# A change to a kernel

A Trainium2 kernel in raw Bass. Each change is traced through the code before it is run; then its result is given, and at the end why.

## The inputs

From the reference program:

~~~python
D_MODEL = 1024
BATCH = 1
SEQ = 512
DEPTH = 2
GROUP_WIDTH = 256
MIX_WIDTH = 4 * GROUP_WIDTH
NORM_EPS = 1e-6
SSM_HEADS = 4
SSM_HEAD_DIM = 64
SSM_GROUPS = 2
SSM_STATE = 64
SSM_CONV = 4
SSM_CHUNK = 128
SSM_XBC = SSM_HEADS * SSM_HEAD_DIM + 2 * SSM_GROUPS * SSM_STATE
SSM_IN = GROUP_WIDTH + SSM_XBC + SSM_HEADS
LRU_BLOCKS = 4
LRU_BLOCK_DIM = 64
LRU_CONV = 4
LRU_C = 8.0
LRU_IN = 2 * GROUP_WIDTH
RWKV_HEADS = 4
RWKV_HEAD_DIM = 64
RWKV_DECAY_LORA = 64
RWKV_ICLR_LORA = 64
RWKV_GATE_LORA = 128
RWKV_GN_EPS = 64e-5
RWKV_IN = 3 * GROUP_WIDTH + RWKV_DECAY_LORA + RWKV_ICLR_LORA + RWKV_GATE_LORA
NSA_HEADS = 4
NSA_HEAD_DIM = 64
NSA_CMP_STRIDE = 16
NSA_CMP_LEN = 2 * NSA_CMP_STRIDE
NSA_CMP_HIDDEN = 256
NSA_SEL_BLOCK = 64
NSA_SEL_TOPN = 16
NSA_WINDOW = 512
NSA_Q_BLOCK = 128
NSA_FORCE = 1e4
NSA_IN = NSA_HEADS * NSA_HEAD_DIM + 6 * NSA_HEAD_DIM + 3 * NSA_HEADS
N_IN = SSM_IN + LRU_IN + RWKV_IN + NSA_IN
PEER_HEADS = 8
PEER_NKEYS = 128
PEER_KEY_DIM = 128
~~~

The reference program's inputs, by name, type and shape:

~~~text
x: float32 [1, 512, 1024]
mix_norm: float32 [2, 1024]
w_in: float32 [2, 1024, 2960]
w_out: float32 [2, 1024, 1024]
ssm_conv_w: float32 [2, 4, 512]
ssm_conv_b: float32 [2, 512]
ssm_dt_bias: float32 [2, 4]
ssm_a_log: float32 [2, 4]
ssm_d: float32 [2, 4]
ssm_norm: float32 [2, 256]
lru_conv_w: float32 [2, 4, 256]
lru_conv_b: float32 [2, 256]
lru_wa: float32 [2, 4, 64, 64]
lru_ba: float32 [2, 4, 64]
lru_wi: float32 [2, 4, 64, 64]
lru_bi: float32 [2, 4, 64]
lru_lambda: float32 [2, 256]
rwkv_mu: float32 [2, 1024]
rwkv_w0: float32 [2, 256]
rwkv_w2: float32 [2, 64, 256]
rwkv_a0: float32 [2, 256]
rwkv_a2: float32 [2, 64, 256]
rwkv_g2: float32 [2, 128, 256]
rwkv_kk: float32 [2, 256]
rwkv_ka: float32 [2, 256]
rwkv_rk: float32 [2, 4, 64]
rwkv_ln_w: float32 [2, 256]
rwkv_ln_b: float32 [2, 256]
nsa_cmp_pos: float32 [2, 2, 32, 64]
nsa_cmp_w1: float32 [2, 2, 2048, 256]
nsa_cmp_w2: float32 [2, 2, 256, 64]
ffn_norm: float32 [2, 1024]
peer_wq: float32 [2, 1024, 2048]
peer_keys: float32 [2, 8, 2, 128, 128]
peer_u: float32 [2, 16384, 1024]
peer_v: float32 [2, 16384, 1024]
final_norm: float32 [1024]
~~~

## The kernel

This version passes the check below. Parts that the changes do not touch are left out, as marked.

~~~python
import math
from contextlib import ExitStack, contextmanager
import numpy as np
import concourse.bass as bass
from concourse import mybir
F32 = mybir.dt.float32
F32R = mybir.dt.float32r
U32 = mybir.dt.uint32
ALU = mybir.AluOpType
ACT = mybir.ActivationFunctionType
AX = mybir.AxisListType
P = 128
SEQ = 512
DM = 1024
DEPTH = 2
TT = SEQ // P
# ... lines 17 to 22 left out
T_Q, T_CMP, T_KSKW, T_VSVW = 19, 21, 22, 23
N_COLS = 24
LEAD = 4
SLOTS = 4
VEC = {}
def _columns():
    at = 0
    for name, n in (("mix_norm", 8), ("ffn_norm", 8), ("ssm_cw", 16), ("ssm_cb", 4), ("ssm_norm", 2), ("ssm_d", 2),
# ... lines 31 to 33 left out
        VEC[name] = at
# ... lines 35 to 40 left out
def stage(nc, *names):
    with ExitStack() as held:
        sems = {n: held.enter_context(nc.semaphore(n)) for n in names}
        with nc.Block() as block:
            yield block, sems
        for s in sems.values():
            nc.sync.sem_clear(s)
        nc.all_engine_barrier()
def in_order(engine, done):
    count = [0]
    def step(instruction):
        count[0] += 1
# ... lines 53 to 60 stand in the diff
            step(nc.gpsimd.memset(k.ones[:, :], 1.0))
            def keep(out, src, pattern, base, mult, op=ALU.is_ge, fill=0.0):
                step(nc.gpsimd.affine_select(out=out, in_=src, compare_op=op, fill=fill, base=base,
                                             pattern=pattern, channel_multiplier=mult))
            one = k.ones[:, :]
            keep(k.ident[:, :], one, [[-1, P]], 0, 1, ALU.is_equal)
            keep(k.upper[:, :], one, [[1, P]], 0, -1)
# ... lines 68 to 71 left out
                o = one.rearrange("p (n w) -> p n w", w=b)
                keep(m, o, [[-b, P // b], [0, b]], 0, 1)
                keep(m, m, [[b, P // b], [0, b]], b - 1, -1)
            step(nc.gpsimd.memset(k.reset[:, :], 1.0))
            step(nc.gpsimd.memset(k.reset[:, :].rearrange("p (c w) -> p c w", w=32)[:, :, 0:1], 0.0))
            step(nc.gpsimd.iota(k.iota16[:, :], pattern=[[1, 16]], base=0, channel_multiplier=0,
                                allow_small_or_imprecise_dtypes=True))
# ... lines 79 to 122 stand in the diff
            dve.wait_ge(s["inverse"], 1)
            for t in range(TT):
                nc.vector.tensor_scalar(k.wide[:, t, :], k.h[:, t, :], k.stat[:, 12 + t:13 + t], None,
# ... lines 126 to 133 stand in the diff
            for b in range(DB):
                for t in range(TT):
                    last = nc.tensor.transpose(k.bank[b][:, t * P:(t + 1) * P], k.wide[:, t, b * P:(b + 1) * P],
                                               k.ident[:, :])
                last.then_inc(s["turned"], 1)
def three_products(nc, out, left, right, first, last):
    nc.tensor.matmul(out, left[0], right[0], start=first, stop=False)
    nc.tensor.matmul(out, left[0], right[1], start=False, stop=False)
    return nc.tensor.matmul(out, left[1], right[0], start=False, stop=last)
def project(nc, k, weights, layer_tile, n_tiles, out, lead, x_hi, x_lo, beside=None):
    per = SLOTS
    trips = n_tiles // per
    with ExitStack() as held:
        w_hi = held.enter_context(nc.sbuf_tensor(f"w_hi{n_tiles}", [P, 2, DM], F32R))
        w_lo = held.enter_context(nc.sbuf_tensor(f"w_lo{n_tiles}", [P, 2, DM], F32R))
        with stage(nc, "tile_done", "act_out", "dve_out", "hi_done", "lo_done", *[f"weights_in{u}" for u in range(per)],
                   *(beside.signals if beside else ())) as (block, s):
            loaded = [s[f"weights_in{u}"] for u in range(per)]
# ... lines 152 to 160 left out
            def _(sp):
                for u in range(per):
                    sp.sem_inc(loaded[u], 16)
                with sp.Fori(1, trips) as it:
                    for u in range(per):
                        sp.wait_ge(s["lo_done"], it * per + (u + 1 - per))
                        sp.dma_start(k.ring[:, u, :], weights[bass.ds(layer_tile + it * per + u, 1), :, :]
                                     .rearrange("a p c -> (a p) c")).then_inc(loaded[u], 16)
            @block.tensor
            def _(pe):
                def trip(it, last_trip):
                    for u in range(per):
                        pe.wait_ge(s["lo_done"], it * per + (u + 1))
                        pe.wait_ge(s["dve_out"] if u % 2 else s["act_out"], it * (per // 2) + (u // 2 + 1))
                        for b in range(DB):
                            c = slice(b * P, (b + 1) * P)
                            last = three_products(nc, k.bank[u][:, :], (w_hi[:, u % 2, c], w_lo[:, u % 2, c]),
                                                  (x_hi[:, b, :], x_lo[:, b, :]), b == 0, b == DB - 1)
                        last.then_inc(s["tile_done"], 1)
                if beside:
                    with pe.Fori(0, beside.GATES_BEFORE) as it:
                        trip(it, False)
                    beside.gate_products(pe, s)
                    trip(beside.GATES_BEFORE, False)
                    beside.turn_small(pe, s)
                    with pe.Fori(beside.GATES_BEFORE + 1, trips) as it:
# ... lines 187 to 189 left out
            def place(it, u):
                at = it * per + u
                at = slice(at, at + 1) if isinstance(it, int) else bass.ds(at, 1)
                return out[:, at, lead:lead + SEQ].rearrange("p a t -> p (a t)")
            @block.scalar
            def _(act):
                def hi(it, u):
                    act.wait_ge(loaded[u % per], it * 16 + 16 * (u // per + 1))
                    nc.scalar.copy(w_hi[:, u % 2, :], k.ring[:, u % per, :]).then_inc(s["hi_done"], 1)
                act.sem_inc(s["act_out"], per // 2)
                hi(0, 0)
                hi(0, 1)
                def trip(it, last_trip):
                    for u in range(per):
                        act.wait_ge(s["tile_done"], it * per + (u + 1))
                        if not (last_trip and u + 2 >= per):
                            hi(it, u + 2)
                        if u % 2 == 0:
                            nc.scalar.copy(place(it, u), k.bank[u][:, :]).then_inc(s["act_out"], 1)
                        if beside:
                            beside.scalar(act, s, it * per + u)
                trips_of(act, trip, beside is not None)
            @block.vector
            def _(dve):
                def low(it, u):
                    dve.wait_ge(s["hi_done"], it * per + (u + 1))
                    nc.vector.tensor_tensor(w_lo[:, u % 2, :], k.ring[:, u % per, :], w_hi[:, u % 2, :].bitcast(F32),
                                            ALU.subtract).then_inc(s["lo_done"], 1)
# ... lines 218 to 220 left out
                def trip(it, last_trip):
                    for u in range(per):
# ... lines 223 to 227 left out
                        if beside:
                            beside.vector(dve, s, it * per + u)
                trips_of(dve, trip, beside is not None)
def lay_out(a):
    L = DEPTH
    f = np.ascontiguousarray
    w = a["w_in"]
    s0, s1, s2 = 772, 1284, 2308
    cols = np.concatenate([np.arange(s0, s0 + 512), np.arange(0, 768)])
# ... lines 237 to 242 left out
    wi = np.zeros((L, DM, N_COLS * P), np.float32)
    for tile, which in ((T_GATE, cols), (T_SMALL, small), (T_R, rest)):
# ... lines 245 to 249 left out
    rows = lambda v: np.broadcast_to(v[:, None, :], (L, P, v.shape[1]))
    vecs = np.concatenate([
        chan(a["mix_norm"], 8), chan(a["ffn_norm"], 8), conv(a["ssm_conv_w"], 4), chan(a["ssm_conv_b"], 4),
# ... lines 253 to 259 left out
    assert vecs.shape[2] == N_VEC
    return {
        "x": f(a["x"].reshape(TT, P, DM).transpose(1, 0, 2).reshape(P, TT * DM)),
        "w_in": tile_w(wi, N_COLS),
        "vecs": f(vecs),
        "lru_w": f(np.stack([a["lru_wa"].reshape(L, 2, P, 64), a["lru_wi"].reshape(L, 2, P, 64)], axis=1)
                   .transpose(0, 3, 1, 2, 4).reshape(L, P, 256)),
        "lora": f(np.concatenate([np.concatenate([a["rwkv_w2"], a["rwkv_a2"]], axis=1), a["rwkv_g2"]], axis=2)),
# ... lines 268 to 271 left out
        "peer_keys": f(a["peer_keys"].reshape(L, 16, P, P).transpose(0, 3, 1, 2).reshape(L, P, 16 * P)),
# ... lines 273 to 277 left out
def conv(nc, k, step, out, tile, weight, bias):
    src = k.cols[:, tile, :]
    step(nc.vector.tensor_scalar(out, src[:, LEAD - 3:LEAD - 3 + SEQ], k.vec[:, weight:weight + 1],
                                 k.vec[:, bias:bias + 1], ALU.mult, ALU.add))
    for tap in range(1, 4):
        step(nc.vector.scalar_tensor_tensor(out=out, in0=src[:, LEAD - 3 + tap:LEAD - 3 + tap + SEQ],
                                            scalar=k.vec[:, weight + tap:weight + tap + 1], in1=out,
# ... lines 285 to 296 left out
def ssd_mixer(nc, k, xbc, sz):
    H = SSD_HEADS
    with ExitStack() as held:
        def sb(name, shape):
            return held.enter_context(nc.sbuf_tensor(name, shape, F32))
        c_pad = sb("ssd_c_pad", [P, 2, SEQ])
        decay = k.wide[:, 2:4, :].rearrange("p a c -> p (a c)").rearrange("p (t h l) -> p t h l", t=TT, h=H)
# ... lines 304 to 315 left out
        with stage(nc, "dve_done",
                   "sums", "cs_out", "diffs", "exps", "row_exps", "turned", "xdt_ready", "c_ready", "gram",
# ... lines 318 to 320 left out
            def _(act):
                act.wait_ge(s["sums"], 1 + TT)
                for t in range(TT):
                    nc.scalar.activation(row_decay[:, t, :, :].rearrange("p h l -> p (h l)"), k.bank[t][:, :],
                                         ACT.Exp).then_inc(s["row_exps"], 1)
                act.wait_ge(s["diffs"], 1)
                nc.scalar.activation(to_end[:, :], to_end[:, :], ACT.Exp).then_inc(s["exps"], 1)
                act.wait_ge(s["diffs"], 2)
                nc.scalar.activation(decay, decay, ACT.Exp).then_inc(s["exps"], 1)
                for g in range(2):
                    act.wait_ge(s["gated"], g + 1)
                    nc.scalar.activation(k.xT[:, g, :], y[:, g, :], ACT.Square).then_inc(s["squared"], 1)
                for g in range(2):
                    act.wait_ge(s["norm_var"], g + 1)
                    nc.scalar.activation(k.xT[:, 2 + g, :], k.xT[:, 2 + g, :], ACT.Sqrt).then_inc(s["norm_dev"], 1)
            @block.vector
            def _(dve):
# ... lines 338 to 363 left out
                dve.wait_ge(s["turned"], 3)
# ... lines 365 to 398 left out
                for g in range(2):
                    step(nc.vector.scalar_tensor_tensor(out=y[:, g, :], in0=xbc[:, g, :],
                                                        scalar=k.vec[:, VEC["ssm_d"] + g:VEC["ssm_d"] + g + 1],
# ... lines 402 to 413 left out
            def _(pe):
# ... lines 415 to 421 left out
                for i in range(3):
                    for t in range(TT):
                        last = nc.tensor.transpose(k.bank[5 + i][:, t * P:(t + 1) * P], xbc[:, i, t * P:(t + 1) * P], k.ident[:, :])
                    last.then_inc(s["turned"], 1)
# ... lines 426 to 452 left out
class MixersBeside:
# ... lines 454 to 487 left out
    def scalar(self, act, s, tile):
        nc, k = self.nc, self.k
        if tile == 9:
            act.wait_ge(s["lam_abs"], 1)
            nc.scalar.activation(self.l1[:, :], self.l4[:, :], ACT.Exp, scale=-1.0).then_inc(s["lam_exp"], 1)
        if tile in (12, 13):
            i = tile - 12
            act.wait_ge(s["gates_sum"], i + 1)
            for n, (dst, b) in enumerate(((self.rate, "lru_ba"), (self.gate_i, "lru_bi"))):
                nc.scalar.activation(dst[:, i, :], k.bank[self.BANK + 2 * i + n][:, :], ACT.Sigmoid,
                                     bias=k.vec[:, VEC[b] + i:VEC[b] + i + 1]).then_inc(s["sigmoids"], 1)
# ... lines 499 to 503 left out
        if tile == 17:
            act.wait_ge(s["act_out"], 4)
            act.wait_ge(s["dve_out"], 4)
            nc.scalar.activation(self.gel, k.cols[:, T_GATE:T_GATE + 2, LEAD:LEAD + SEQ], ACT.Gelu_apprx_tanh).then_inc(s["gelu_done"], 1)
            nc.scalar.activation(self.ea[:, :], k.vec[:, VEC["a_log"]:VEC["a_log"] + SSD_HEADS], ACT.Exp).then_inc(s["a_exp"], 1)
            act.wait_ge(s["dt_abs"], 1)
            nc.scalar.activation(k.dt[:, :], self.t3[:, :], ACT.Exp, scale=-1.0).then_inc(s["dt_exp"], 1)
        if tile == 18:
# ... lines 512 to 515 left out
            nc.scalar.activation(self.silu_z, k.cols[:, T_Z:T_Z + 2, LEAD:LEAD + SEQ], ACT.Silu).then_inc(s["silu_done"], 1)
# ... lines 517 to 596 left out
def rwkv_prepare(nc, k, r):
# ... lines 598 to 600 left out
    vec = lambda name, i: k.vec[:, VEC[name] + i:VEC[name] + i + 1]
# ... lines 602 to 607 left out
    with stage(nc, "dve_done", "mixed_in", "padded", "lora_in", "lora_out", "gates", "kk_ready", "kk_sq", "kk_sum",
               "kk_var", "kk_dev", "scanned", "exps", "rk_ready", "rk_sum", "zeroed", "operands", "spread") as (block, s):
        @block.gpsimd
        def _(pool):
            nc.gpsimd.memset(r.lpad[:, :, :], 0.0).then_inc(s["zeroed"], 1)
            nc.gpsimd.memset(r.b_pad[:, :, :, :].rearrange("p i n t -> p (i n t)"), 0.0).then_inc(s["zeroed"], 1)
            nc.gpsimd.memset(r.a_pad[:, :, :, :].rearrange("p i n t -> p (i n t)"), 0.0).then_inc(s["zeroed"], 1)
        @block.scalar
        def _(act):
# ... lines 617 to 619 left out
            for i in range(2):
                act.wait_ge(s["lora_out"], 3 * i + 1)
                nc.scalar.activation(sig_w[:, i, :], k.bank[i][:, :], ACT.Sigmoid, bias=vec("w0", i)).then_inc(s["gates"], 1)
                act.wait_ge(s["lora_out"], 3 * i + 2)
                nc.scalar.activation(a[:, i, :], k.bank[2 + i][:, :], ACT.Sigmoid, bias=vec("a0", i)).then_inc(s["gates"], 1)
            act.wait_ge(s["mixed_in"], 1)
            for i in range(2):
                nc.scalar.activation(kk[:, i, :], mix[:, 2 + i, :], ACT.Copy, scale=vec("kk", i)).then_inc(s["kk_ready"], 1)
# ... lines 628 to 633 left out
            nc.scalar.activation(pdec, total, ACT.Exp, scale=-DECAY).then_inc(s["exps"], 1)
            nc.scalar.activation(inv, total, ACT.Exp, scale=DECAY).then_inc(s["exps"], 1)
            nc.scalar.activation(prev, prev, ACT.Exp, scale=-DECAY).then_inc(s["exps"], 1)
            act.wait_ge(s["kk_var"], 2)
            nc.scalar.activation(tmp, tmp, ACT.Sqrt).then_inc(s["kk_dev"], 1)
            act.wait_ge(s["zeroed"], 3)
            for n, (pad, at, src) in enumerate(((r.b_pad, 0, r.beta), (r.a_pad, 0, r.alpha), (r.a_pad, 2, r.rho))):
                act.wait_ge(s["operands"], n + 1)
                for i in range(2):
                    for e in range(2):
                        q = slice(64 * e, 64 * e + 64)
                        nc.scalar.copy(pad[q, i, at + e, :], src[q, i, :]).then_inc(s["spread"], 1)
        @block.vector
        def _(dve):
# ... lines 648 to 651 left out
            def low_rank_inputs():
                mixed(6)
                mixed(7)
                dve.wait_ge(s["zeroed"], 1)
# ... lines 656 to 700 left out
        def _(pe):
            pe.wait_ge(s["lora_in"], 2)
            for i in range(2):
                for n, rhs in ((0, r.lpad[:, 0, :]), (1, r.lpad[:, 1, :]), (2, mix[:, 7, :])):
                    w = k.lora[:, (n // 2) * 256 + i * P:(n // 2) * 256 + (i + 1) * P]
                    nc.tensor.matmul(k.bank[2 * n + i][:, :], w, rhs, start=True, stop=True).then_inc(s["lora_out"], 1)
            pe.wait_ge(s["kk_sq"], 1)
            for i in range(2):
                nc.tensor.matmul(k.bank[6 + i][:, :], k.same[64][:, :], tmp[:, i, :], start=True, stop=True).then_inc(s["kk_sum"], 1)
            pe.wait_ge(s["rk_ready"], 2)
            for i in range(2):
                nc.tensor.matmul(k.bank[i][:, :], k.same[64][:, :], tmp[:, i, :], start=True, stop=True).then_inc(s["rk_sum"], 1)
def rwkv_chunks(nc, k, r):
# ... lines 714 to 726 left out
    with stage(nc, "zeroed", "dve_done", "act_done",
# ... lines 728 to 734 left out
        def _(pe):
            mm = nc.tensor.matmul
            def turn(i, t):
# ... lines 738 to 740 left out
                last.then_inc(s[f"turned{i}"], 1)
# ... lines 742 to 838 left out
        def _(dve):
# ... lines 840 to 850 left out
            for t in range(TT):
# ... lines 852 to 893 left out
                if t == 0:
                    dve.wait_ge(s["zeroed"], 1)
# ... lines 896 to 913 left out
        def _(act):
# ... lines 915 to 917 left out
            for t in range(TT):
                c = slice(t * P, (t + 1) * P)
                for i in pairs:
                    X, Y, Z, V = mid(i)
                    hh = of_pair(i)
                    act.wait_ge(s[f"turned{i}"], t + 1)
# ... lines 924 to 929 left out
                for name, after_step, dst, at in (("n2t", "n2", N2T, 3), ("xt", "n4", XT, 3), ("q", "tq", Q, 0)):
                    for i in pairs:
                        pe_did(act, i, after_step, t)
                        cp(dst[:, of_pair(i), :], two(mid(i)[at], 0)).then_inc(s[f"act_kept{i}"], 1)
# ... lines 934 to 949 left out
        def _(pool):
# ... lines 951 to 956 left out
            nc.gpsimd.memset(k.cols[:, 0:16, LEAD:LEAD + SEQ], 0.0).then_inc(s["zeroed"], 1)
# ... lines 958 to 991 left out
def attention(nc, k, a):
# ... lines 993 to 998 left out
    S, X, PT = 3, 3, 2
    with stage(nc, "dve_done", "pool_done", "bias_ready", "moved", "keys_ready", "values_turned", "values_ready",
# ... lines 1001 to 1003 left out
        def _(sp):
            sp.dma_start(a.keys[64:P, 0, 1, :], k.cols[0:64, T_KSKW, LEAD:LEAD + SEQ]).then_inc(s["moved"], 16)
            sp.dma_start(a.keys[0:64, 1, 0, :], k.cols[64:P, T_KSKW, LEAD:LEAD + SEQ]).then_inc(s["moved"], 16)
            sp.dma_start(a.w1[:, :], a.w1_dram).then_inc(s["w1_in"], 16)
            sp.dma_start(a.w2[:, :], a.w2_dram).then_inc(s["w1_in"], 16)
            sp.wait_ge(s["w1_in"], 32)
            sp.wait_ge(s["moved"], 32)
        @block.gpsimd
        def _(pool):
            step = in_order(pool, s["pool_done"])
            step(nc.gpsimd.iota(a.dist[:, :], pattern=[[-1, SEQ]], base=384, channel_multiplier=1,
                                allow_small_or_imprecise_dtypes=True))
            for h in range(4):
                step(nc.gpsimd.tensor_scalar(a.alibi[h][:, :], a.dist[:, :], -(2.0 ** (-2.0 * (h + 1))), 0.0, ALU.mult, ALU.add))
                nc.gpsimd.affine_select(out=a.alibi[h][:, :], in_=a.alibi[h][:, :], compare_op=ALU.is_ge, fill=NEG, base=384,
                                        pattern=[[-1, SEQ]], channel_multiplier=1).then_inc(s["bias_ready"], 1)
            pool.wait_ge(s["gate_ready"], 1)
            for u, (qt, h, br) in enumerate(units):
                pool.wait_ge(s["inverse"], u + 1)
                w = a.weights[:, u % X, 0:width(u)]
                nc.gpsimd.tensor_scalar(w, w, a.inv[:, u:u + 1], a.gate[:, qt, 3 * h + 1 + br:3 * h + 2 + br],
                                        ALU.mult, ALU.mult).then_inc(s["scaled"], 1)
        @block.vector
        def _(dve):
# ... lines 1028 to 1033 left out
            nc.vector.memset(a.keys[0:64, 1, 1, :], 0.0).then_inc(s["keys_ready"], 1)
            dve.wait_ge(s["values_turned"], 1)
            nc.vector.tensor_copy(a.vT[:, :, :], k.bank[7][:, :].rearrange("p (t c) -> p t c", t=TT)).then_inc(s["values_ready"], 1)
            for u, (qt, h, br) in enumerate(units):
# ... lines 1038 to 1040 left out
                if u >= X:
                    dve.wait_ge(s["turned"], u - X + 1)
# ... lines 1043 to 1047 left out
                if u >= 1:
                    dve.wait_ge(s["exps"], u)
                    nc.vector.reciprocal(a.inv[:, u - 1:u], a.total[:, u - 1:u]).then_inc(s["inverse"], 1)
                if gather.get(u) == ():
                    step(nc.vector.memset(a.blocks[:, :, :, :].rearrange("p v j n -> p (v j n)"), 0.0))
                elif u in gather:
                    v, half = gather[u]
                    q, at = slice(64 * v, 64 * v + 64), LEAD + 16 * half
                    src = k.cols[q, T_CMP, at:at + 31 * 16].rearrange("p (n j) -> p j n", j=16)
                    pos = k.vec[q, VEC["pos"] + 16 * half:VEC["pos"] + 16 * half + 16].unsqueeze(2).to_broadcast([64, 16, 31])
                    nc.vector.tensor_tensor(a.blocks[q, v, 16 * half:16 * half + 16, 0:31], src, pos, ALU.add).then_inc(s["blocks_ready"], 1)
            dve.wait_ge(s["exps"], n)
            nc.vector.reciprocal(a.inv[:, n - 1:n], a.total[:, n - 1:n]).then_inc(s["inverse"], 1)
# ... lines 1061 to 1064 left out
        def _(act):
            nc.scalar.activation(a.gate[:, :, :], k.smallT[:, :, 4:16], ACT.Sigmoid).then_inc(s["gate_ready"], 1)
            for i in range(n + 2):
                if i < n:
                    act.wait_ge(s["biased"], i + 1)
                    w = a.weights[:, i % X, 0:width(i)]
                    nc.scalar.activation(w, w, ACT.Exp, bias=a.neg_max[:, i:i + 1],
                                         accum_out=a.total[:, i:i + 1]).then_inc(s["exps"], 1)
                u = i - 2
                if u >= 0:
                    act.wait_ge(s["turned"], u + 1)
                    if u >= PT:
                        act.wait_ge(s["summed"], u - PT + 1)
                    nc.scalar.copy(a.turned[:, u % PT, 0:width(u)], k.bank[3 + u % PT][:, 0:width(u)]).then_inc(s["kept"], 1)
        @block.tensor
        def _(pe):
# ... lines 1081 to 1086 left out
            for i in range(n + 3):
                if i < n:
# ... lines 1089 to 1091 left out
                    nc.tensor.matmul(k.bank[i % S][:, 0:width(i)], k.cols[:, T_Q + h // 2, LEAD + qt * P:LEAD + (qt + 1) * P],
                                     a.keys[:, br, h % 2, 0:width(i)], start=True, stop=True).then_inc(s["scores"], 1)
# ... lines 1094 to 1102 left out
                if 0 <= u < n:
                    pe.wait_ge(s["scaled"], u + 1)
# ... lines 1105 to 1109 left out
                    last.then_inc(s["turned"], 1)
# ... lines 1111 to 1119 left out
def carry_and_compressed(nc, k, r, a, w_out):
# ... lines 1121 to 1125 left out
    with ExitStack() as held:
# ... lines 1127 to 1139 left out
        with stage(nc, "dve_done", "carried", "stepped", "y_done", "y_ready", "mean_sum", "dev_ready", "squares", "var_sum",
# ... lines 1141 to 1143 left out
            def _(sp):
                for c in range(SLOTS):
                    sp.dma_start(k.ring[:, c, :], w_out(c)).then_inc(s["rows_in"], 16)
                sp.wait_ge(s["rows_in"], 16 * SLOTS)
            @block.gpsimd
            def _(pool):
                nc.gpsimd.iota(dist[:, :, :], pattern=[[P, TT], [-16, NBLK]], base=-31, channel_multiplier=1,
                               allow_small_or_imprecise_dtypes=True).then_inc(s["dist_ready"], 1)
            @block.vector
            def _(dve):
# ... lines 1154 to 1209 left out
                dve.wait_ge(s["turned"], 1)
# ... lines 1211 to 1230 left out
            def _(act):
                for m in range(2):
                    nc.scalar.activation(hidden[:, m, :, :].rearrange("p v n -> p (v n)"), k.bank[7][:, m * 2 * NBLK:(m + 1) * 2 * NBLK],
                                         ACT.Gelu_apprx_tanh).then_inc(s["hidden_ready"], 1)
                act.wait_ge(s["shifted"], 1)
                nc.scalar.activation(flat, flat, ACT.Exp).then_inc(s["exps"], 1)
                for i in range(2):
                    act.wait_ge(s["dev_ready"], i + 1)
                    nc.scalar.activation(sq[:, i, :], dev[:, i, :], ACT.Square).then_inc(s["squares"], 1)
                act.wait_ge(s["var_ready"], 2)
                nc.scalar.activation(sq, sq, ACT.Sqrt).then_inc(s["root"], 1)
            @block.tensor
            def _(pe):
                def compressed(c):
# ... lines 1245 to 1260 left out
                    if c == 15:
# ... lines 1262 to 1264 left out
                        last.then_inc(s["turned"], 1)
# ... lines 1266 to 1286 left out
                for i in range(2):
                    pe.wait_ge(s["squares"], i + 1)
# ... lines 1289 to 1313 left out
def output_projection(nc, k, A, l):
    with ExitStack() as held:
# ... lines 1316 to 1319 left out
        with stage(nc, "block_done", "hi_done", "lo_done", "added", "weights_in0", "weights_in1", "weights_in2", "weights_in3") as (block, s):
            loaded = (s["weights_in0"], s["weights_in1"], s["weights_in2"], s["weights_in3"])
            @block.sync
            def _(sp):
                for c in range(SLOTS):
                    sp.sem_inc(loaded[c], 16)
                for c in range(SLOTS, DB):
                    sp.wait_ge(s["lo_done"], c - SLOTS + 1)
                    sp.dma_start(k.ring[:, c % SLOTS, :], A["w_out"][bass.ds(l, 1), c, :, :].rearrange("a p c -> (a p) c")).then_inc(loaded[c % SLOTS], 16)
            @block.scalar
            def _(act):
                for c in range(DB):
                    act.wait_ge(loaded[c % SLOTS], 16 * (c // SLOTS + 1))
                    if c >= 2:
                        act.wait_ge(s["block_done"], c - 1)
                    nc.scalar.copy(m_hi[:, c % 2, :], k.mixed[:, c, :])
                    nc.scalar.copy(w_hi[:, c % 2, :], k.ring[:, c % SLOTS, :]).then_inc(s["hi_done"], 1)
            @block.tensor
            def _(pe):
                for c in range(DB):
                    pe.wait_ge(s["lo_done"], c + 1)
                    for t in range(TT):
                        for half in range(2):
                            token, o = slice(t * P, (t + 1) * P), slice(half * 512, (half + 1) * 512)
                            last = three_products(nc, k.bank[2 * t + half][:, :], (m_hi[:, c % 2, token], m_lo[:, c % 2, token]),
                                                  (w_hi[:, c % 2, o], w_lo[:, c % 2, o]), c == 0, c == DB - 1)
                    last.then_inc(s["block_done"], 1)
            @block.vector
            def _(dve):
                for c in range(DB):
                    dve.wait_ge(s["hi_done"], c + 1)
                    nc.vector.tensor_tensor(m_lo[:, c % 2, :], k.mixed[:, c, :], m_hi[:, c % 2, :].bitcast(F32), ALU.subtract)
                    nc.vector.tensor_tensor(w_lo[:, c % 2, :], k.ring[:, c % SLOTS, :], w_hi[:, c % 2, :].bitcast(F32),
                                            ALU.subtract).then_inc(s["lo_done"], 1)
                dve.wait_ge(s["block_done"], DB)
                for t in range(TT):
                    for half in range(2):
                        o = slice(half * 512, (half + 1) * 512)
                        nc.vector.tensor_tensor(k.h[:, t, o], k.h[:, t, o], k.bank[2 * t + half][:, :], ALU.add).then_inc(s["added"], 1)
# ... lines 1359 to 1380 left out
READ = 8
# ... lines 1382 to 1422 left out
def query_and_rank(nc, k, p, A, l, x_hi, x_lo, w_hi, w_lo):
    tiles = 2 * HEADS
    with stage(nc, "tile_done", "q_out", "scores", "ranked", "dve_done", "hi_done", "lo_done", "gain_in", "x_ready",
# ... lines 1426 to 1428 left out
        def _(sp):
            sp.dma_start(p.gain[:, :], A["ffn_row"][bass.ds(l, 1), :].to_broadcast([P, DM])).then_inc(s["gain_in"], 16)
            for n in range(SLOTS, tiles):
                sp.wait_ge(s["lo_done"], n - SLOTS + 1)
                sp.dma_start(k.ring[:, n % SLOTS, :], A["peer_wq"][bass.ds(l * tiles + n, 1), :, :]
                             .rearrange("a p c -> (a p) c")).then_inc(loaded[n % SLOTS], 16)
        @block.scalar
        def _(act):
            def high(n):
                if n >= SLOTS:
                    act.wait_ge(loaded[n % SLOTS], 16 * (n // SLOTS))
                nc.scalar.copy(w_hi[:, n % 2, :], k.ring[:, n % SLOTS, :]).then_inc(s["hi_done"], 1)
            high(0)
            high(1)
            for n in range(tiles):
                act.wait_ge(s["tile_done"], n + 1)
                if n + 2 < tiles:
                    high(n + 2)
                if n >= 2:
                    act.wait_ge(s["scores"], n - 1)
                nc.scalar.copy(p.q[:, n % 2, :], k.bank[n % 4][:, :]).then_inc(s["q_out"], 1)
        @block.gpsimd
        def _(pool):
            for n in range(tiles):
                pool.wait_ge(s["hi_done"], n + 1)
                nc.gpsimd.tensor_tensor(w_lo[:, n % 2, :], k.ring[:, n % SLOTS, :], w_hi[:, n % 2, :].bitcast(F32),
                                        ALU.subtract).then_inc(s["lo_done"], 1)
            pool.wait_ge(s["gain_in"], 16)
            for t in range(SPARSE):
                nc.gpsimd.tensor_tensor(k.wide[:, t, :], k.wide[:, t, :], p.gain[:, :], ALU.mult).then_inc(s["x_ready"], 1)
            pool.wait_ge(s["x_ready"], SPARSE)
        @block.tensor
        def _(pe):
# ... lines 1462 to 1469 left out
            for n in range(tiles):
                pe.wait_ge(s["lo_done"], n + 1)
# ... lines 1472 to 1502 left out
def choose_chunk(nc, k, p, s, dve, mark, settle, t):
# ... lines 1504 to 1509 left out
    for at, rows, cols in ((0, slice(0, 4), TOP), (4 * TOP, slice(4, TOP), 4)):
# ... lines 1511 to 1534 left out
    if nth >= 2:
        dve.wait_ge(s["turned"], nth - 1)
# ... lines 1537 to 1586 left out
def experts(nc, k, p, A, l):
    with stage(nc, "dve_done", "shifted", "exps", "indexed", "chosen", "turned", "kept", "hot1", "hot2", "hot1_act", "spread", "copied",
# ... lines 1589 to 1598 left out
        more_acts = k.wide[:, SPARSE:TT, :].rearrange("p a c -> p (a c)").rearrange("p (n t) -> p n t", t=DENSE)
# ... lines 1600 to 1607 left out
        def _(sp):
            def load_u(j):
                if j >= U_RING:
                    sp.wait_ge(s["u_done"], j - U_RING + 1)
                sp.dma_start(u_raw[:, j % U_RING, :], A["peer_ut"][bass.ds(l * TILES + j, 1), :, :]
                             .rearrange("a p c -> (a p) c")).then_inc(u_in[j % U_RING], 16)
            def load_v(j):
                if j >= V_RING:
                    sp.wait_ge(s["v_done"], j - V_RING + 1)
                sp.dma_start(k.ring[:, j % V_RING, :], A["peer_uv"][bass.ds((l * TILES + j) * P, P), DM:2 * DM]).then_inc(v_in[j % V_RING], 16)
# ... lines 1618 to 1637 left out
        def _(pool):
            def gather(n):
# ... lines 1640 to 1644 left out
                nc.gpsimd.indirect_dma_start(out=p.slots[:, n % ROW_SLOTS, :], out_offset=None, in_=A["peer_uv"],
                                             in_offset=bass.IndirectOffsetOnAxis(ap=p.rows[:, t, pick:pick + 1], axis=0),
# ... lines 1647 to 1667 left out
        def _(pe):
            def turn(t):
# ... lines 1670 to 1674 left out
                last.then_inc(s["turned"], 1)
# ... lines 1676 to 1685 left out
            def with_u(j):
                pe.wait_ge(u_in[j % U_RING], 16 * (j // U_RING + 1))
                if bank_before[j] is not None:
# ... lines 1689 to 1691 left out
                for b in range(DB):
                    last = nc.tensor.matmul(k.bank[bank_of[j]][:, 0:DENSE], u_raw[:, j % U_RING, b * P:(b + 1) * P], p.x_late[:, b, :],
# ... lines 1694 to 1730 left out
        def _(act):
# ... lines 1732 to 1735 left out
            def keep(t):
                act.wait_ge(s["turned"], t - SPARSE + 1)
# ... lines 1738 to 1752 left out
            def gates(q):
                act.wait_ge(s["hot1"], q + 1)
                for n in range(4):
                    hot = p.hot1[:, 4 * (q % 2) + n, :]
                    last = nc.scalar.activation(hot, hot, ACT.Copy, scale=p.picks[:, 2, 4 * q + n:4 * q + n + 1])
# ... lines 1758 to 1791 left out
        def _(dve):
# ... lines 1793 to 1803 left out
            def dot(n):
# ... lines 1805 to 1807 left out
                nc.vector.tensor_tensor_reduce(out=u, in0=u, in1=k.wide[:, t, :], scale=1.0, scalar=0.0, op0=ALU.mult,
                                               op1=ALU.add, accum_out=p.dots[:, t, pick:pick + 1]).then_inc(s["dots"], 1)
# ... lines 1810 to 1859 left out
            dve.wait_ge(s["v_done"], TILES)
            for o in range(4):
                t, half = SPARSE + o // 2, slice(o % 2 * 512, (o % 2 + 1) * 512)
                nc.vector.tensor_tensor(k.h[:, t, half], k.h[:, t, half], k.bank[4 + o][:, :], ALU.add).then_inc(s["y_added"], 1)
            nc.vector.tensor_scalar(k.first_row[:, :], k.first_row[:, :], float(P * P), None, ALU.add).then_inc(s["y_added"], 1)
            dve.wait_ge(s["y_added"], 5)
            dve.wait_ge(s["summed"], STEPS)
# ... lines 1867 to 1873 stand in the diff
            return held.enter_context(nc.sbuf_tensor(name, shape, dt))
        p = Named()
        p.gates = gates
        p.best = sb("peer_best", [P, TT, 2 * HEADS, TOP])
        p.index = sb("peer_index", [P, TT, 2 * HEADS, TOP], U32)
        p.x_late = sb("peer_x_late", [P, DB, DENSE])
        p.rest = sb("peer_rest", [P, 4, P])
        with ExitStack() as first:
            def fb(name, shape, dt=F32):
                return first.enter_context(nc.sbuf_tensor(name, shape, dt))
            p.keys = fb("peer_keys", [P, 2 * HEADS * P])
            p.q = fb("peer_q", [P, 2, SEQ])
            p.gain = fb("peer_gain", [P, DM])
# ... lines 1887 to 1893 stand in the diff
        p.top = sb("peer_top", [P, HEADS, TOP])
        p.where = sb("peer_where", [P, HEADS, TOP], U32)
        p.rank = sb("peer_rank", [P, 2, P], U32)
        p.rank_f = sb("peer_rank_f", [P, 2, P])
        p.wide_rank = p.rest[:, 0, :]
        p.chosen = sb("peer_chosen", [P, 3, P])
        p.total = sb("peer_total", [P, HEADS])
# ... lines 1901 to 1911 left out
        experts(nc, k, p, A, l)
def final_norm(nc, k, A, out):
    with stage(nc, "gain_in", "squares", "variance", "deviation", "dve_done", "normed", "stored") as (block, s):
        @block.sync
        def _(sp):
            sp.dma_start(k.xT[:, 0:2, :].rearrange("p a c -> p (a c)"), A["final_norm"].to_broadcast([P, DM])).then_inc(s["gain_in"], 16)
            for t in range(TT):
                sp.wait_ge(s["normed"], t + 1)
                sp.dma_start(out[t * P:(t + 1) * P, :], k.wide[:, t, :]).then_inc(s["stored"], 16)
            sp.wait_ge(s["stored"], 16 * TT)
        @block.scalar
        def _(act):
            for t in range(TT):
                if t:
                    act.wait_ge(s["squares"], t)
                nc.scalar.activation(k.xT[:, 2:4, :].rearrange("p a c -> p (a c)"), k.h[:, t, :], ACT.Square,
                                     accum_out=k.stat[:, t:t + 1]).then_inc(s["squares"], 1)
            act.wait_ge(s["variance"], 1)
            nc.scalar.activation(k.stat[:, 8:12], k.stat[:, 4:8], ACT.Sqrt).then_inc(s["deviation"], 1)
        @block.vector
        def _(dve):
            step = in_order(dve, s["dve_done"])
            dve.wait_ge(s["squares"], TT)
            nc.vector.tensor_scalar(k.stat[:, 4:8], k.stat[:, 0:4], 1.0 / DM, EPS, ALU.mult, ALU.add).then_inc(s["variance"], 1)
            dve.wait_ge(s["deviation"], 1)
            step(nc.vector.reciprocal(k.stat[:, 12:16], k.stat[:, 8:12]))
            dve.wait_ge(s["gain_in"], 16)
            for t in range(TT):
                nc.vector.scalar_tensor_tensor(out=k.wide[:, t, :], in0=k.h[:, t, :], scalar=k.stat[:, 12 + t:13 + t],
                                               in1=k.xT[:, 0:2, :].rearrange("p a c -> p (a c)"),
                                               op0=ALU.mult, op1=ALU.mult).then_inc(s["normed"], 1)
def program(nc, A, out):
    ctx = ExitStack()
    with ctx:
        def sb(name, shape, dt=F32):
            return ctx.enter_context(nc.sbuf_tensor(name, shape, dt))
# ... lines 1948 to 1950 left out
        k.wide = sb("wide", [P, TT, DM])
        k.ring = sb("ring", [P, SLOTS, DB * P])
        k.vec = sb("vec", [P, N_VEC])
        k.stat = sb("stat", [P, 32])
# ... lines 1955 to 1957 left out
        k.lru_w = sb("lru_w", [P, 2, 2, 64])
        k.lora = sb("lora", [P, 512])
# ... lines 1960 to 1963 left out
        k.lower = sb("lower", [P, P])
        k.same = {b: sb(f"same{b}", [P, P]) for b in (8, 16, 32, 64)}
        k.reset = sb("reset", [P, SEQ])
        k.iota16 = sb("iota16", [P, 16])
        k.iota128 = sb("iota128", [P, P])
        k.first_row = sb("first_row", [P, 1])
# ... lines 1970 to 1992 stand in the diff
                r = Named()
                r.p_end = held.enter_context(nc.sbuf_tensor("rw_p_end", [P, 2, NCH], F32))
                rwkv_mixer(nc, k, r)
                nsa_mixer(nc, k, r, A, l)
                output_projection(nc, k, A, l)
            peer(nc, k, A, l, gates)
        final_norm(nc, k, A, out)
def kernel(**inputs):
# ... lines 2001 to 2004 left out
    A = {n[3:]: nc.dram_tensor(n, a.shape, mybir.dt.from_np(a.dtype), kind="ExternalInput").ap() for n, a in arrays.items()}
    out = nc.dram_tensor("out", (SEQ, DM), F32, kind="ExternalOutput").ap()
    program(nc, A, out)
    r = run_bass_kernel_spmd(nc, [arrays], core_ids=[0])
    return r.results[0]["out"].reshape(1, SEQ, DM)
~~~

## The check

Each version is built for the chip and then run in the instruction-level simulator with its race detector on. The run must end, and the outputs must be finite and agree with the reference within bounds. A version can fail by a data race, a semaphore race, a deadlock, NaN or inf, wrong values, a read of memory that it has not written, or a refusal by the build. The simulator fills memory that was never written with NaN and refuses most reads of bytes that still belong to an earlier tile. The race detector takes semaphore waits and drains, with what follows from them, as order. Queue order serves between TensorE's matmuls and transposes, except in the row-tile case below; on another engine it does not order a compute instruction's write after an earlier compute instruction's read, whatever the distance. It also counts as data races, when nothing orders them, two engines on one PSUM bank and 32-partition quadrant, reads included; two matmuls from different row tiles of one tiling mode into one bank and quadrant; and two Pool instructions in which different Q7 cores both read or both write the same 16 partitions, the cores being counted from each operand's start partition. A wait on an engine's compute instruction covers its earlier compute instructions. Most reads of SBUF or PSUM bytes last written under another tensor's name are refused, padding included.

## Change 1, to the kernel above

~~~diff
--- before.py
+++ after.py
@@ -53,8 +53,12 @@
         instruction.then_inc(done, 1)
         engine.wait_ge(done, count[0])
     return step
-def make_constants(nc, k):
-    with stage(nc, "const_done") as (block, s):
+def make_constants(nc, k, x):
+    with stage(nc, "const_done", "x_in") as (block, s):
+        @block.sync
+        def _(sp):
+            sp.dma_start(k.h[:, :, :].rearrange("p t c -> p (t c)"), x).then_inc(s["x_in"], 16)
+            sp.wait_ge(s["x_in"], 16)
         @block.gpsimd
         def _(pool):
             step = in_order(pool, s["const_done"])
@@ -79,44 +83,45 @@
             step(nc.gpsimd.iota(k.iota128[:, :], pattern=[[1, P]], base=0, channel_multiplier=0,
                                 allow_small_or_imprecise_dtypes=True))
             step(nc.gpsimd.memset(k.first_row[:, :], 0.0))
-def load_layer_vectors(nc, k, A, l):
-    with stage(nc, "vectors_in", "zeroed") as (block, s):
+def norm_and_transpose(nc, k, gain, hi, lo, weights, layer_tile, beside, late=None):
+    ON_DVE = (2, 4, 6)
+    with stage(nc, "weights_in", "beside_in", "zeroed", "squares", "dve_squares", "variance", "deviation", "inverse", "scaled", "turned",
+               "hi_done", "late_act", "late_dve", "lo_done") as (block, s):
         @block.sync
         def _(sp):
-            for dst, name in ((k.vec[:, :], "vecs"), (k.lru_w[:, :, :, :].rearrange("p n i j -> p (n i j)"), "lru_w"),
-                              (k.lora[:, :], "lora")):
-                sp.dma_start(dst, A[name][bass.ds(l, 1), :, :].rearrange("a p c -> (a p) c")).then_inc(s["vectors_in"], 16)
-            sp.wait_ge(s["vectors_in"], 48)
-        @block.gpsimd
-        def _(pool):
-            nc.gpsimd.memset(k.cols[:, :, 0:LEAD], 0.0).then_inc(s["zeroed"], 1)
-def norm_and_transpose(nc, k, gain, hi, lo, weights, layer_tile, keys=None, late=None):
-    with stage(nc, "weights_in", "squares", "variance", "deviation", "inverse", "scaled", "turned", "hi_done", "lo_done") as (block, s):
-        @block.sync
-        def _(sp):
+            for dst, src in beside:
+                sp.dma_start(dst, src).then_inc(s["beside_in"], 16)
             for u in range(SLOTS):
                 sp.dma_start(k.ring[:, u, :], weights[bass.ds(layer_tile + u, 1), :, :].rearrange("a p c -> (a p) c")).then_inc(s["weights_in"], 16)
-            if keys:
-                sp.dma_start(keys[0], keys[1]).then_inc(s["weights_in"], 16)
-            sp.wait_ge(s["weights_in"], 16 * SLOTS + (16 if keys else 0))
+            sp.wait_ge(s["weights_in"], 16 * SLOTS)
+            sp.wait_ge(s["beside_in"], 16 * len(beside))
+        if late is None:
+            @block.gpsimd
+            def _(pool):
+                nc.gpsimd.memset(k.cols[:, :, 0:LEAD], 0.0).then_inc(s["zeroed"], 1)
         @block.scalar
         def _(act):
-            for t in range(TT):
+            for t in range(2):
                 if t:
                     act.wait_ge(s["squares"], t)
                 nc.scalar.activation(k.wide[:, 0, :], k.h[:, t, :], ACT.Square,
                                      accum_out=k.stat[:, t:t + 1]).then_inc(s["squares"], 1)
             act.wait_ge(s["variance"], 1)
             nc.scalar.activation(k.stat[:, 8:12], k.stat[:, 4:8], ACT.Sqrt).then_inc(s["deviation"], 1)
+            act.wait_ge(s["beside_in"], 16 * len(beside))
             for b in range(DB):
                 act.wait_ge(s["turned"], b + 1)
-                last = nc.scalar.activation(hi[:, b, :], k.bank[b][:, :], ACT.Copy, scale=k.vec[:, gain + b:gain + b + 1])
-                if late is not None:
-                    last = nc.scalar.activation(late[:, b, :], k.bank[b][:, SEQ - late.shape[2]:], ACT.Copy, scale=k.vec[:, gain + b:gain + b + 1])
-                last.then_inc(s["hi_done"], 1)
+                nc.scalar.activation(hi[:, b, :], k.bank[b][:, :], ACT.Copy, scale=k.vec[:, gain + b:gain + b + 1]).then_inc(s["hi_done"], 1)
+                if late is not None and b not in ON_DVE:
+                    nc.scalar.activation(late[:, b, :], k.bank[b][:, SEQ - late.shape[2]:], ACT.Copy,
+                                         scale=k.vec[:, gain + b:gain + b + 1]).then_inc(s["late_act"], 1)
         @block.vector
         def _(dve):
-            dve.wait_ge(s["squares"], TT)
+            for t in range(2, TT):
+                nc.vector.tensor_tensor_reduce(out=k.wide[:, t, :], in0=k.h[:, t, :], in1=k.h[:, t, :], scale=1.0, scalar=0.0, op0=ALU.mult,
+                                               op1=ALU.add, accum_out=k.stat[:, t:t + 1]).then_inc(s["dve_squares"], 1)
+            dve.wait_ge(s["dve_squares"], TT - 2)
+            dve.wait_ge(s["squares"], 2)
             nc.vector.tensor_scalar(k.stat[:, 4:8], k.stat[:, 0:4], 1.0 / DM, EPS, ALU.mult, ALU.add).then_inc(s["variance"], 1)
             dve.wait_ge(s["deviation"], 1)
             nc.vector.reciprocal(k.stat[:, 12:16], k.stat[:, 8:12]).then_inc(s["inverse"], 1)
@@ -126,8 +131,13 @@
                                         ALU.mult).then_inc(s["scaled"], 1)
             for b in range(DB):
                 dve.wait_ge(s["hi_done"], b + 1)
+                if late is not None and b not in ON_DVE:
+                    dve.wait_ge(s["late_act"], b + 1 - len([c for c in ON_DVE if c < b]))
                 nc.vector.scalar_tensor_tensor(out=lo[:, b, :], in0=k.bank[b][:, :], scalar=k.vec[:, gain + b:gain + b + 1],
                                                in1=hi[:, b, :].bitcast(F32), op0=ALU.mult, op1=ALU.subtract).then_inc(s["lo_done"], 1)
+                if late is not None and b in ON_DVE:
+                    nc.vector.tensor_scalar(late[:, b, :], k.bank[b][:, SEQ - late.shape[2]:], k.vec[:, gain + b:gain + b + 1], None,
+                                            ALU.mult).then_inc(s["late_dve"], 1)
         @block.tensor
         def _(pe):
             pe.wait_ge(s["scaled"], TT)
@@ -1867,7 +1877,6 @@
     nc.gpsimd.dma_reset()
     for sem in k.row_in:
         nc.gpsimd.sem_clear(sem)
-    nc.all_engine_barrier()
 def peer(nc, k, A, l, gates):
     with ExitStack() as held:
         def sb(name, shape, dt=F32):
@@ -1887,7 +1896,7 @@
             x_hi, x_lo = fb("ffn_x_hi", [P, DB, SEQ], F32R), fb("ffn_x_lo", [P, DB, SEQ], F32R)
             w_hi, w_lo = fb("peer_w_hi", [P, 2, DM], F32R), fb("peer_w_lo", [P, 2, DM], F32R)
             norm_and_transpose(nc, k, VEC["ffn_norm"], x_hi, x_lo, A["peer_wq"], l * 16,
-                               (p.keys[:, :], A["peer_keys"][bass.ds(l, 1), :, :].rearrange("a p c -> (a p) c")), p.x_late)
+                               [(p.keys[:, :], A["peer_keys"][bass.ds(l, 1), :, :].rearrange("a p c -> (a p) c"))], p.x_late)
             query_and_rank(nc, k, p, A, l, x_hi, x_lo, w_hi, w_lo)
         p.index_f = sb("peer_index_f", [P, 2 * HEADS, TOP])
         p.sums = sb("peer_sums", [P, HEADS, TOP, TOP])
@@ -1970,23 +1979,20 @@
         k.bank = [ctx.enter_context(nc.psum_tensor(f"bank{i}", [P, 512], F32)) for i in range(8)]
         k.row_in = [ctx.enter_context(nc.semaphore(f"row_in{n}")) for n in range(ROW_SLOTS)]
         gates = nc.dram_tensor("gates", (P, TILES // READ, GROUPS, READ * GROUP), F32, kind="Internal").ap()
-        make_constants(nc, k)
-        with stage(nc, "x_in") as (block, s):
-            @block.sync
-            def _(sp):
-                sp.dma_start(k.h[:, :, :].rearrange("p t c -> p (t c)"), A["x"]).then_inc(s["x_in"], 16)
-                sp.wait_ge(s["x_in"], 16)
+        make_constants(nc, k, A["x"])
         with nc.Fori(0, DEPTH) as l:
             with ExitStack() as held:
                 k.cols = held.enter_context(nc.sbuf_tensor("cols", [P, N_COLS, LEAD + SEQ], F32))
                 k.mixed = held.enter_context(nc.sbuf_tensor("mixed", [P, DB, SEQ], F32))
-                load_layer_vectors(nc, k, A, l)
                 with ExitStack() as ssd:
                     xbc = ssd.enter_context(nc.sbuf_tensor("ssd_xbc", [P, 4, SEQ], F32))
                     silu_z = ssd.enter_context(nc.sbuf_tensor("ssd_silu_z", [P, 2, SEQ], F32))
                     with ExitStack() as split:
                         x_hi, x_lo = (split.enter_context(nc.sbuf_tensor(n, [P, DB, SEQ], F32R)) for n in ("mix_x_hi", "mix_x_lo"))
-                        norm_and_transpose(nc, k, VEC["mix_norm"], x_hi, x_lo, A["w_in"], l * N_COLS)
+                        vectors = ((k.vec[:, :], A["vecs"]), (k.lru_w[:, :, :, :].rearrange("p n i j -> p (n i j)"), A["lru_w"]),
+                                   (k.lora[:, :], A["lora"]))
+                        norm_and_transpose(nc, k, VEC["mix_norm"], x_hi, x_lo, A["w_in"], l * N_COLS,
+                                           [(dst, src[bass.ds(l, 1), :, :].rearrange("a p c -> (a p) c")) for dst, src in vectors])
                         project(nc, k, A["w_in"], l * N_COLS, N_COLS, k.cols, LEAD, x_hi, x_lo,
                                 MixersBeside(nc, k, split, xbc[:, :, :], silu_z[:, :, :]))
                     ssd_mixer(nc, k, xbc, silu_z)
~~~

### Trace

1. Hunks in order, with no judgement.
- `make_constants(nc, k, x)`: the stage gains `x_in` and a sync block that loads `k.h`. The separate `x_in` stage goes.
- `load_layer_vectors` goes. Its three loads become the `beside` list of `norm_and_transpose`, on `beside_in`. Its memset of `k.cols[:, :, 0:LEAD]` becomes a Pool block taken when `late is None`.
- `norm_and_transpose`: squares for t = 0, 1 stay on ACT; t = 2, 3 move to DVE with `dve_squares`. `late` blocks 2, 4, 6 move to DVE; the rest stay on ACT with `late_act`.
- After `dma_reset` and the `row_in` clears, `nc.all_engine_barrier()` goes.
- `peer` passes a one-element list for the keys. `program` passes three vector pairs.

2. `make_constants`. Sync runs `sp.dma_start(k.h...)` and `sp.wait_ge(s["x_in"], 16)`; Pool writes `k.ones`, `k.ident`, `k.reset` and so on. Does anything in this stage touch `k.h`? None of the printed Pool lines does. One DMA adds 16 and the wait needs all 16, so the data has landed before the sync block ends. `stage` then clears and runs `nc.all_engine_barrier()`, and the first read of `k.h` is in the loop. The destination view is [P, 4096] and `A["x"]` is built as (P, TT*DM), so the shapes match.

3. Loading beside the norm, mixer call. `beside` has three pairs, so `beside_in` ends at 48. The sources are `A["vecs"]`, `A["lru_w"]` and `A["lora"]`, sliced with `bass.ds(l, 1)` and flattened, exactly the former expressions. Three DMAs share one semaphore, and the Trainium skill's DMA page warns that intermediate values do not tell which bytes have landed. Both waits, on SP and on ACT, ask for `16 * len(beside)` = 48, the full total, so no partial count can satisfy them. `weights_in` is waited at 64 for four ring loads, again the total.

4. Who reads `k.vec` in this stage? ACT reads `scale=k.vec[:, gain + b...]`, after `act.wait_ge(s["beside_in"], 48)` in its own program. DVE reads it as the scalar of `scalar_tensor_tensor`, with no `beside_in` wait of its own. It does have `dve.wait_ge(s["hi_done"], b + 1)`, and the first `hi_done` increment comes from an ACT instruction behind the 48. So the DVE read is ordered transitively, already at b = 0. The DVE `late` reads come later still.
In the peer call `beside` has length 1, the wait is 16, and `k.vec` was loaded at the start of the layer. `p.keys` is read in the next stage, after `sp.wait_ge(s["beside_in"], 16)` and the stage barrier.

5. Does the load of `k.vec` in layer 1 overtake layer 0 readers now that a barrier is gone? `experts` is a `stage`, whose exit runs the block end, the clears and `nc.all_engine_barrier()`. The removed barrier came after that one. All layer 0 uses of `k.vec`, `k.ring`, `k.wide` and the banks lie before the remaining barrier, which closes this.

6. `row_in` clears without the final barrier. `nc.gpsimd.sem_clear(sem)` is on Pool, after the `experts` barrier, so earlier waits and increments are ordered before it. The next gathers are issued by Pool itself through `indirect_dma_start` in the next `experts`. A next wait on another engine stands after several stage barriers that Pool also passes: norm, project and the mixers. So neither side of the clear is open. After the last layer, `final_norm` is a stage and ends with a barrier too. `dma_reset` is on Pool's queue; the loads that can now run beside it are issued from sync. The Trainium skill does not say what `dma_reset` touches, so this stays a small uncertainty with no line showing a fault.

7. The cols memset. Pool writes `k.cols[:, :, 0:LEAD]` in the norm stage. Others in that stage write `k.wide`, `k.stat`, `hi`, `lo`, `k.ring`, the banks and the vectors; none touches `k.cols`, which is allocated before the call. `project` writes from column `lead` in a later stage. Readers such as `conv`, at `LEAD - 3`, come after the stage barrier. In the peer call `late` is given, so no memset runs on freed storage.

8. The squares, by hand.
- ACT t=0: writes `wide[:, 0]`, `stat[:, 0]`, squares=1. ACT t=1: waits 1, writes `wide[:, 0]` again and `stat[:, 1]`, squares=2.
- DVE t=2: reads `h[:, 2]` twice, writes `wide[:, 2]`, `stat[:, 2]`. t=3: `wide[:, 3]`, `stat[:, 3]`. dve_squares=2.
- DVE waits `dve_squares` 2 and `squares` 2, then reads `stat[:, 0:4]`.

Is a same-engine accumulator read stale? The Vector page says the pipeline drain does not make such a read safe; the wait on `dve_squares` is exactly the semaphore needed. Both inputs start at partition 0, so the mismatched-quadrant hang does not arise. The form with `scale`, `scalar=0.0` and `accum_out` is the one that `dot` uses. The sums are plain fp32 sums of squares over 1024, divided by DM later.

9. Reuse of `wide`. DVE then scales into `wide[:, 0..3]`. `wide[:, 0]` was last written by ACT, covered by `squares` 2. Slots 2 and 3 were written by DVE, covered by `dve_squares` 2. `reciprocal` is awaited through `inverse`. PE waits `scaled` 4 before transposing. All ordered.

10. The `late` split and banks. ACT increments `late_act` for b = 0, 1, 3, 5, 7: values 1 to 5. DVE waits: b=0 gives 1; b=1 gives 2; b=3 gives 4-1=3; b=5 gives 6-2=4; b=7 gives 8-3=5. Each equals the value after ACT's own late read of that bank, so DVE never reads bank b beside ACT.
For b = 2, 4, 6, ACT reads bank b only for `hi`, DVE waits `hi_done` b+1, then takes both reads itself. ACT may already be at bank b+1, a different bank. PE writes bank b before `turned` b+1 and does not return to it. No bank conflict.

11. Operand check of the DVE `late` write: one PSUM tensor input, an SBUF [P,1] scalar, fp32 SBUF output, the `None, ALU.mult` form already used for scaling. `late` blocks 0, 1, 3, 5, 7 come from ACT and 2, 4, 6 from DVE, so all eight are written under `p.x_late` before `experts`. `late_dve` and `zeroed` have no waiter; the stage end covers them.

12. Deadlock check. ACT's `beside_in` wait follows its `deviation` increment and depends only on sync DMAs, which wait on nothing. DVE waits on ACT's `late_act` b, which waits on PE's `turned`, which waits on `scaled`, already issued by DVE. No cycle.

13. Weighing. No fault was found. The riskiest new access is DVE's read of bank b and `k.vec` while ACT shares them; in the peer call `dve.wait_ge(s["late_act"], ...)` with `hi_done` closes the bank, and in the mixer call `hi_done`, behind ACT's wait of 48, closes `k.vec`. The remaining doubt is the lost barrier after `dma_reset`. The forecast is that the version passes.

Verdict before the run: it passes the check (chance of passing: 90 in 100).

### Result

The version passed the check. It also gave the right result on a Trainium2 chip.

## Why change 1 passed

A near version failed with a data race:

~~~text
PsumBankConflict: PSUM bank conflict (core 0): DVE READ(bank0) and the earlier Activation READ(bank0) both use PSUM bank 0, partitions 0-31, and nothing orders them: the earlier instruction is Activation instruction #293 and engine DVE is only synchronized with Activation instructions through #292.
Prior Instruction I-4487 : ACT Activation out=[dt.float32@peer_x_late_set:[[2048, 128], [1, 256]]] in=[dt.float32@bank0_set+256:[[512, 128], [1, 256]], 0, dt.float32@vec_set+8:[[118, 128], [1, 1]], 0] func=ActivationFunctionType.Copy  update:S[late_done]++1
[cut]
~~~

From that version to this one:

~~~diff
--- before.py
+++ after.py
@@ -87,5 +87,5 @@
     ON_DVE = (2, 4, 6)
     with stage(nc, "weights_in", "beside_in", "zeroed", "squares", "dve_squares", "variance", "deviation", "inverse", "scaled", "turned",
-               "hi_done", "late_done", "lo_done") as (block, s):
+               "hi_done", "late_act", "late_dve", "lo_done") as (block, s):
         @block.sync
         def _(sp):
@@ -115,5 +115,5 @@
                 if late is not None and b not in ON_DVE:
                     nc.scalar.activation(late[:, b, :], k.bank[b][:, SEQ - late.shape[2]:], ACT.Copy,
-                                         scale=k.vec[:, gain + b:gain + b + 1]).then_inc(s["late_done"], 1)
+                                         scale=k.vec[:, gain + b:gain + b + 1]).then_inc(s["late_act"], 1)
         @block.vector
         def _(dve):
@@ -132,9 +132,11 @@
             for b in range(DB):
                 dve.wait_ge(s["hi_done"], b + 1)
+                if late is not None and b not in ON_DVE:
+                    dve.wait_ge(s["late_act"], b + 1 - len([c for c in ON_DVE if c < b]))
                 nc.vector.scalar_tensor_tensor(out=lo[:, b, :], in0=k.bank[b][:, :], scalar=k.vec[:, gain + b:gain + b + 1],
                                                in1=hi[:, b, :].bitcast(F32), op0=ALU.mult, op1=ALU.subtract).then_inc(s["lo_done"], 1)
                 if late is not None and b in ON_DVE:
                     nc.vector.tensor_scalar(late[:, b, :], k.bank[b][:, SEQ - late.shape[2]:], k.vec[:, gain + b:gain + b + 1], None,
-                                            ALU.mult).then_inc(s["late_done"], 1)
+                                            ALU.mult).then_inc(s["late_dve"], 1)
         @block.tensor
         def _(pe):
~~~

The place most likely to break is a PSUM bank in the peer call. For b = 0, 1, 3, 5, 7, ACT reads bank b twice: once for `hi`, which carries `hi_done`, then for `late`. A wait on `hi_done` covers that instruction and earlier ones, not the later `late` read.

The near version had only `dve.wait_ge(s["hi_done"], b + 1)` before the DVE read of `k.bank[b]`. Its message fits block 0: the ACT instruction writes `peer_x_late_set` from `bank0_set+256`, updates `late_done`, and DVE is synchronized only through #292 while the late read is #293. The DVE instruction is not printed in full; it is likely the `lo` `scalar_tensor_tensor`.

Here `dve.wait_ge(s["late_act"], b + 1 - len([c for c in ON_DVE if c < b]))` asks for 1, 2, 3, 4, 5, exactly the count after ACT's own late read. The split into `late_act` and `late_dve` matters too: on one shared semaphore, DVE's increments for blocks 2, 4, 6 could meet those counts early. For 2, 4, 6 ACT reads the bank only for `hi`, so `hi_done` suffices.

The rule, no two engines on one bank and quadrant at once, reads included, stands in the check, the message and the Trainium skill's PSUM page.

The trace in hindsight. Step 10 decided it: it counted `late_act` as 1, 2, 3, 4, 5 against the DVE waits, and step 4 closed the unguarded `k.vec` read through ACT's wait of 48. Both recount correctly. Step 10 did not state why one shared semaphore would be too weak, though its counts rely on the split. Step 6 rested on left-out lines: neither the waits on `row_in` nor what `dma_reset` touches is printed. The pass shows that dropping the barrier there caused no fault the check detects, and the chip run gave the right result; neither proves the general case.

To carry over. When a second read of a PSUM bank follows the instruction that signals another engine, check that the other engine is ordered after that second read before it uses that bank and quadrant. Check too that no other engine's increment of the counted semaphore can meet that count early.
